# A change to a kernel

A Trainium2 kernel in raw Bass. Each change is traced through the code before it is run; then its result is given, and at the end why.

## The inputs

From the reference program:

~~~python
D_MODEL = 1024
BATCH = 1
SEQ = 256
DEPTH = 2
DEC_BATCH = 1
DEC_SEQ = 256
PAST_LEN = 128
N_MIXERS = 2
N_A_LAYERS = (DEPTH + 1) // 2
N_B_LAYERS = DEPTH // 2
N_HEADS = 4
HEAD_DIM = D_MODEL // N_HEADS
CHUNK = 128
N_GATE_COLS = 4 * N_HEADS
M_INIT = -1e30
HEAD_NORM_EPS = 1e-6
CONV_W = 3
N_EXPERTS = 16
N_GROUPS = 4
EXPERTS_PER_GROUP = N_EXPERTS // N_GROUPS
TOP_K = 2
D_EXPERT = 256
LN_EPS = 1e-5
ALPHA = (2.0 * DEPTH) ** 0.25
BETA = (8.0 * DEPTH) ** -0.25
kernel_name = "hybrid_mlstm_shortconv_grouped_moe_encoder"
F32 = jnp.float32
_drawn_inputs = setup_inputs
def setup_inputs(seed: int = 0) -> dict:
    key = jax.random.key(seed)
    ks = jax.random.split(key, 20)
    d = D_MODEL
    i_bias = _normal(ks[5], (N_A_LAYERS, 2, N_HEADS), 0.1)
    f_bias = jnp.linspace(3.0, 6.0, N_HEADS, dtype=F32)[None, None, :] + _normal(ks[6], (N_A_LAYERS, 2, N_HEADS), 0.1)
    b_gate = jnp.stack([i_bias, f_bias], axis=2).reshape(N_A_LAYERS, N_GATE_COLS)
    return {
        "x_prompt": _normal(ks[0], (BATCH, SEQ, d), 1.0),
        "x_sample": _normal(ks[1], (DEC_BATCH, DEC_SEQ, d), 1.0),
        "router_w": _normal(ks[2], (d, N_EXPERTS), d ** -0.5),
        "router_b": _normal(ks[3], (N_EXPERTS,), 0.01),
        "mlstm_w_in": _normal(ks[4], (N_A_LAYERS, d, 4 * d + N_GATE_COLS), d ** -0.5),
        "mlstm_b_gate": b_gate,
        "mlstm_norm_g": 1.0 + _normal(ks[7], (N_A_LAYERS, d), 0.02),
        "mlstm_w_out": _normal(ks[8], (N_A_LAYERS, d, d), BETA * d ** -0.5),
        "conv_w_in": _normal(ks[9], (N_B_LAYERS, d, 3 * d), d ** -0.5),
        "conv_w": _normal(ks[10], (N_B_LAYERS, CONV_W, d), CONV_W ** -0.5),
        "conv_w_out": _normal(ks[11], (N_B_LAYERS, d, d), BETA * d ** -0.5),
        "ln1_g": 1.0 + _normal(ks[12], (DEPTH, d), 0.02),
        "ln1_b": _normal(ks[13], (DEPTH, d), 0.02),
        "moe_w_gu": _normal(ks[14], (DEPTH, N_EXPERTS, d, 2 * D_EXPERT), d ** -0.5),
        "moe_w_down": _normal(ks[15], (DEPTH, N_EXPERTS, D_EXPERT, d), BETA * D_EXPERT ** -0.5),
        "ln2_g": 1.0 + _normal(ks[16], (DEPTH, d), 0.02),
        "ln2_b": _normal(ks[17], (DEPTH, d), 0.02),
    }
def setup_inputs(seed=0):
    import zlib
    import numpy as np
    out = dict(_drawn_inputs(seed))
    spreads = {}
    factors = {}
    for name, (base, spread) in spreads.items():
        noise = np.random.default_rng([zlib.crc32(name.encode()), seed]).standard_normal(out[name].shape)
        drawn = base * np.exp(spread * noise) if base else spread * noise
        out[name] = __import__('jax').numpy.asarray(drawn.astype(out[name].dtype))
    for name, factor in factors.items():
        out[name] = (out[name] * factor).astype(out[name].dtype)
    return out
~~~

## The kernel

This version passes the check below. Parts that the changes do not touch are left out, as marked.

~~~python
from contextlib import ExitStack
import concourse.bass as bass
from concourse import mybir
ALU = mybir.AluOpType
ACT = mybir.ActivationFunctionType
AX = mybir.AxisListType
F32 = mybir.dt.float32
F32R = mybir.dt.float32r
I32 = mybir.dt.int32
U32 = mybir.dt.uint32
P = 128
NO_ROW = 2048.0
# ... lines 13 to 15 left out
        self.engine, self.sem, self.n, self.turn = engine, sem, 0, 0
# ... lines 17 to 19 left out
    def wait(self, but=0):
        self.engine.wait_ge(self.sem, self.turn + self.n - but)
    def loop(self, turn, per_turn):
        self.turn, self.before, self.per_turn = turn * per_turn, self.n, per_turn
# ... lines 24 to 26 left out
def trunk(nc, gate_cols, router_cols, x_prompt, x_sample, router_w, router_b, mlstm_w_in, mlstm_b_gate, mlstm_norm_g, mlstm_w_out,
          conv_w_in, conv_w, conv_w_out, ln1_g, ln1_b, moe_w_gu, moe_w_down, ln2_g, ln2_b,
          y_prompt, y_sample, PLACES=P):
    S = x_prompt.shape[1]
    D = x_prompt.shape[2]
    T = 2 * S
    NT = T // P
    KC = D // P
# ... lines 35 to 38 left out
    HD = D // NH
# ... lines 40 to 45 left out
    assert (S, D, NT, KC, NH, HD, FE) == (256, 1024, 4, 8, 4, 256, 256)
# ... lines 47 to 53 left out
    before = []
# ... lines 55 to 60 left out
    with ctx:
# ... lines 62 to 70 left out
        ln_g = sb("ln_g", [P, D])
        ln_b = sb("ln_b", [P, D])
# ... lines 73 to 75 left out
        earlier = sb("earlier", [P, P], F32R)
# ... lines 77 to 88 left out
        eps_ln = sb("eps_ln", [P, 1])
# ... lines 90 to 97 left out
        mean_var = sb("mean_var", [P, NT, 2])
        std = sb("std", [P, NT])
# ... lines 100 to 122 left out
        ps = ctx.enter_context(nc.psum_tensor("ps", [P, 8, 512], F32))
        x_dram = [nc.dram_tensor(f"x_of_experts_{n}", (T, D), F32, kind="Internal").ap() for n in range(2)]
        m_dram = nc.dram_tensor("running_maxima", (NH, 2 * T), F32, kind="Internal").ap()
        y_dram = [nc.dram_tensor(f"expert_out_{n}", (2 * T, D), F32, kind="Internal").ap() for n in range(2)]
        def raw(slot):
            return arena[:, slot * UNIT:(slot + 1) * UNIT]
# ... lines 129 to 173 left out
        y_back = [raw(slot).rearrange("p (k d) -> p k d", k=2) for slot in (8, 9, 10, 11)]
# ... lines 175 to 179 left out
        zeros = ln_b[:, 2 * S:D]
# ... lines 181 to 225 left out
        s_stat = sem("norm_stats_ready")
        s_std = sem("norm_std_ready")
# ... lines 228 to 251 left out
        s_ysum = sem("results_summed")
# ... lines 253 to 282 left out
        s_dve = sem("vector_steps")
# ... lines 284 to 300 left out
        def wait_x(eng, call, t):
            if t < NT - 1:
                eng.wait_ge(s_xr, (NT - 1) * call + t + 1)
            else:
                eng.wait_ge(s_xr3, call + 1)
        block = ctx.enter_context(nc.Block())
        @block.sync
        def _(sp):
# ... lines 309 to 311 left out
            def load(slot, src, k):
                sp.dma_start(raw(slot).rearrange("p (k n) -> p k n", k=k), src).then_inc(s_raw[slot], 16)
# ... lines 314 to 320 left out
            for part, half in GROUPS:
                for kh in range(2):
                    if u >= RING1:
                        sp.wait_ge(s_lo, u - RING1 + 1)
                    load(u % RING1, rows4(w_in, 4 * kh, part * D + half * CG), 4)
# ... lines 326 to 333 left out
            def stores(call, targets, source, sem):
                for t in range(NT):
                    wait_x(sp, call, t)
# ... lines 337 to 370 left out
            def late_loads(layer):
# ... lines 372 to 374 left out
                with sp.If(n > PLACES):
# ... lines 376 to 379 left out
                    for r in range(1, ROUNDS):
                        with sp.Fori(0, E) as e:
# ... lines 382 to 384 left out
                            for k in range(2):
                                sp.dma_start(raw(9 + k).rearrange("p (k n) -> p k n", k=4), rows4(gu, 4 * k, 0)
                                             ).then_inc(L["w"], 16)
                            sp.dma_start(raw(8).rearrange("p (k n) -> p k n", k=2),
# ... lines 389 to 415 left out
            order = [(cw_in, part * D + half * CG) for half in range(2) for part in (1, 2, 0)]
# ... lines 417 to 439 left out
        def _(pe):
# ... lines 441 to 510 left out
            def first_tile_sum(layer):
# ... lines 512 to 520 left out
                for half in range(2):
                    place_rows(0, half, last_hot, (last_hi, last_lo), True).then_inc(s_ysum, 1)
            def tile_sum(layer, t, halves=(0, 1)):
                pe.wait_ge(s_ax, NT * layer + t + 1)
                for half in halves:
# ... lines 526 to 529 left out
                    place_rows(t, half, last_hot, (last_hi, last_lo), True).then_inc(s_ysum, 1)
# ... lines 531 to 733 left out
            def experts(layer):
# ... lines 735 to 780 left out
                def down(e, j, turn, left):
# ... lines 782 to 787 left out
                    def part(a, w, first, last):
                        for half in range(2):
                            for k in range(2):
                                at = slice(k * D + half * CG, k * D + (half + 1) * CG)
# ... lines 792 to 836 left out
            def late_experts(layer, n):
                L = late[layer]
                with pe.If(n > PLACES):
# ... lines 840 to 843 left out
                    for r in range(1, ROUNDS):
# ... lines 845 to 850 left out
                        with pe.Fori(0, E) as e:
# ... lines 852 to 859 left out
                            for k in range(KC):
                                ins = pe.matmul(ps[:, 2, :], late_xT[:, k, :],
                                                raw(9 + k // 4)[:, (k % 4) * CG:(k % 4 + 1) * CG],
# ... lines 863 to 870 left out
                            for half in range(2):
                                for k in range(2):
                                    ins = pe.matmul(ps[:, 5 + half, :], h_T[:, 0, k, :],
                                                    raw(8)[:, k * D + half * CG:k * D + (half + 1) * CG],
# ... lines 875 to 931 left out
            tile_sum(0, 3, (1,))
            pe.wait_ge(s_lo, SPLIT_CONV + 1)
            request_remainder(0)
            request_rounded(1)
            conv_T(2)
            conv_T(3)
            request_remainder(1)
            pe.wait_ge(s_xtl, 24)
            second_request(0)
            second_request(1)
            for half in range(2):
                for g in range(3):
                    for kh in range(2):
                        if half == 0 and g == 0:
                            continue
                        pe.wait_ge(s_lo, half * 6 + (SPLIT_CONV + 2 * g + kh + 1))
                        wait = nothing
                        if kh == 0 and half == 1 and g < 2:
                            wait = lambda c, g=g: pe.wait_ge(s_hev, 4 + 4 * g + (c + 1))
                        if kh == 0 and g == 2:
                            wait = lambda c: pe.wait_ge(s_cev, half * 4 + (c + 1))
                        unit_features(kh, kh, 4 * ((3 * half + g) % 2), wait, kh == 1)
            def chunks_ready(kh, t):
                if t == 0:
                    pe.wait_ge(s_glx, 4 * (kh + 1))
                if kh == 0:
                    pe.wait_ge(s_hev, 12 + t + 1)
            out_projection(1, SPLIT_CONV + 12, chunks_ready)
            router(1)
            late_experts(1, experts(1))
            first_tile_sum(1)
            open_last(1)
            for t in range(1, NT):
                tile_sum(1, t)
        @block.scalar
        def _(act):
            def unit_hi(n, slot, loaded, parity):
                act.wait_ge(s_raw[slot], loaded)
                act.wait_ge(s_hl, n + 1)
                act.activation(w_hi[:, parity, :], raw(slot), ACT.Copy).then_inc(s_hi, 1)
            def halves_hi(stage, tiles=range(NT)):
                for t in tiles:
                    for half in range(2):
                        act.wait_ge(s_tr, 8 * stage + 2 * t + half + 1)
                        bank = 4 * half + t if stage < 3 else 2 * t + half
                        act.activation(xt_hi[:, 4 * half:4 * half + 4, t * P:(t + 1) * P],
# ... lines 978 to 985 stand in the diff
                    if t >= 2 and half == 0:
                        act.wait_ge(s_lg, NT * layer + t - 1)
                    act.activation(zT[:, t % 2, 4 * half:4 * half + 4, :],
                                   ps[:, 4 * half + t, :].rearrange("p (c s) -> p c s", c=4), ACT.Copy
                                   ).then_inc(s_za, 1)
                for t in range(NT - 1):
                    root(2 * layer, t)
                    evacuate(t, 0)
                    evacuate(t, 1)
                evacuate(3, 0)
                unit_hi(SPLIT0[layer], 0, raw_count(1 + 2 * layer, 0), 0)
                evacuate(3, 1)
                root(2 * layer, 3)
                act.activation(warm[:, layer, 0:1], eps_ln[:, :], ACT.Exp)
                act.wait_ge(s_rsoft, 2 * layer + 1)
                act.activation(r_prob, r_log, ACT.Exp).then_inc(s_rsoft, 1)
                unit_hi(SPLIT0[layer] + 1, 1, raw_count(1 + 2 * layer, 1), 1)
            halves_hi(0, range(2))
            act.wait_ge(s_par, 16)
            act.activation(gate_w_hi[:, :, :], gate_w[:, :, :], ACT.Copy).then_inc(s_act, 1)
            halves_hi(0, range(2, NT))
            for u in range(2):
                unit_hi(u, u, raw_count(0, u), u)
            act.wait_ge(s_soft, 1)
            act.activation(rows_l, rows_l, ACT.Exp).then_inc(s_soft, 1)
            act.wait_ge(s_soft, 2)
            act.activation(rows_l, rows_l, ACT.Ln, bias=1.0).then_inc(s_soft, 1)
            def evacuate(G, c):
                part, half = GROUPS[G]
                wait_bank(act, G, 2 * G + 1, c)
                bank = ps[:, c, :]
                if part == 0:
                    act.activation(qT[:, half * 4 + c, :], bank, ACT.Copy).then_inc(s_free, 1)
                elif part == 1:
                    act.activation(kT[:, half * 4 + c, :], bank, ACT.Copy, scale=HD ** -0.5).then_inc(s_free, 1)
                elif part == 2:
                    act.activation(v_ext[:, c, 2 * half:2 * half + 2, 0:HD],
                                   bank.rearrange("p (h d) -> p h d", h=2), ACT.Copy).then_inc(s_free, 1)
                else:
                    act.activation(o_sig[:, c, half * CG:(half + 1) * CG], bank, ACT.Sigmoid).then_inc(s_free, 1)
            def head_exp(i):
                act.wait_ge(s_e, i + 1)
                act.activation(exps[:, i % 2, :], exps[:, i % 2, :], ACT.Exp).then_inc(s_exp, 1)
            def forward_scale(i):
                h, b = HEADS[i]
                act.wait_ge(s_rec, i + 1)
                for it in range(2):
                    act.activation(qT[:, 2 * h + it, b * S:(b + 1) * S], ps[:, 4 + it, 0:HD], ACT.Copy,
                                   scale=den_rec[:, i, it:it + 1]).then_inc(s_fwd, 1)
            def head_root(half):
                act.wait_ge(s_hh, 4 * half + 4)
                act.activation(head_std[:, 4 * half:4 * half + 4, :], head_mv[:, 4 * half:4 * half + 4, :, 1], ACT.Sqrt,
                               bias=eps_head[:, :]).then_inc(s_hstd, 1)
# ... lines 1039 to 1070 left out
            for u in range(16):
                if u:
                    unit_hi(u + 1, (u + 1) % RING1, raw_count(0, u + 1), (u + 1) % 2)
                if u == 4:
                    act.wait_ge(s_cols, 1)
                    act.activation(exp_neg_m[:, :, :, :], cols[:, 1], ACT.Exp, scale=-1.0).then_inc(s_em, 1)
# ... lines 1077 to 1086 left out
            def residual_in_bank(t):
                return act.activation(ps[:, 2 * t:2 * t + 2, :], x_back[:, t, :].rearrange("p (b n) -> p b n", b=2),
                                      ACT.Copy, scale=ALPHA if t < 2 else 1.0)
            def residual_scaled(t):
                return act.activation(x_back[:, t, :], x_back[:, t, :], ACT.Copy, scale=ALPHA)
# ... lines 1092 to 1101 left out
            def experts(layer):
# ... lines 1103 to 1115 left out
                def down_hi(e, j, turn):
# ... lines 1117 to 1121 left out
                    act.activation(dn_hi, raw(3 * j + 2), ACT.Copy).then_inc(s_dhi, 1)
                def last_down_hi():
                    act.wait_ge(s_raw[11], raw_count(1 + 2 * layer, 11, 3))
                    act.wait_ge(s_hl, SPLIT0[layer] + 2 * E - 1 + HL_CREDIT)
                    act.activation(w_hi[:, 0, :], raw(11), ACT.Copy).then_inc(s_dhi, 1)
                def result_read(e, j):
# ... lines 1128 to 1132 left out
                    act.activation(ye[:, j % 2, :], ps[:, 5:7, :].rearrange("p b n -> p (b n)"), ACT.Copy,
                                   scale=gate_slot[:, e:e + 1]).then_inc(s_ye, 1)
                def near_result_hi():
                    act.wait_ge(s_dn, E - 2 + (c0 + 1))
                    for half in range(2):
                        act.activation(near_hi[:, 2 * half:2 * half + 2, :],
                                       ps[:, 5 + half, :].rearrange("p (c n) -> p c n", c=2), ACT.Copy,
                                       scale=gate_slot[:, E - 2:E - 1]).then_inc(s_lhi, 1)
                def last_result_hi():
                    act.wait_ge(s_dn, E - 1 + (c0 + 1))
                    for half in range(2):
                        act.activation(last_hi[:, 2 * half:2 * half + 2, :],
                                       ps[:, 5 + half, :].rearrange("p (c n) -> p c n", c=2), ACT.Copy,
                                       scale=gate_slot[:, E - 1:E]).then_inc(s_lhi, 1)
# ... lines 1147 to 1169 left out
                act.activation(warm[:, layer, 1:2], eps_ln[:, :], ACT.Silu)
                gathered_hi(0, 0)
                units(1, 1, 0, 0)
                gathered_hi(1, 1)
                silu(0, 0)
                units(1, 1, 0, 1)
                down_hi(0, 0, 0)
                for e in range(E - 1):
                    step(e, e % 4, e // 4, E - e)
                act.wait_ge(s_routed, layer + 1)
                n = act.value_load(most[0:1, 0:1], min_val=0, max_val=T)
                residual_scaled(3).then_inc(s_xs, 1)
                step(E - 1, 3, 3, 1)
                return n
            def late_experts(layer, n):
                L = late[layer]
                with act.If(n > PLACES):
                    act.wait_ge(s_sca[0], scattered[0] * (layer + 1))
                    for r in range(1, ROUNDS):
                        with act.Fori(0, E) as e:
                            n = e + ((r - 1) * E + 1)
                            act.wait_ge(L["tr"], n)
                            act.activation(late_xT.rearrange("p c s -> p (c s)"),
                                           ps[:, 0:2, :].rearrange("p b n -> p (b n)"), ACT.Copy).then_inc(L["xt"], 1)
                            act.wait_ge(L["gu"], n)
                            act.activation(silu_g[:, 0, :], ps[:, 2, 0:FE], ACT.Silu).then_inc(L["silu"], 1)
                            act.wait_ge(L["htr"], n)
                            act.activation(h_T[:, 0].rearrange("p k s -> p (k s)"), ps[:, 4, 0:2 * P], ACT.Copy
                                           ).then_inc(L["ht"], 1)
                            act.wait_ge(L["dn"], n)
                            act.activation(ye[:, 0, :], ps[:, 5:7, :].rearrange("p b n -> p (b n)"), ACT.Copy,
                                           scale=gate_cur[:, 0:1]).then_inc(L["ye"], 1)
                            act.wait_ge(L["sca"], n * 16)
                    act.wait_ge(L["tr"], E * (ROUNDS - 1) + 1)
                    for t in range(2):
                        residual_in_bank(t).then_inc(L["xt"], 1)
                    act.wait_ge(L["y"], 16 * 5)
                    for t in range(2, NT):
                        residual_scaled(t).then_inc(L["xt"], 1)
                    act.wait_ge(L["ys"], 3)
            late_experts(0, experts(0))
            act.activation(warm[:, 0, 2:3], eps_ln[:, :], ACT.Sqrt)
            root(1, 0)
            last_residuals(0)
            root(1, 1)
            halves_hi(3, (0,))
# ... lines 1216 to 1223 stand in the diff
            def g_hi(c):
                act.activation(xt_hi[:, c, :], g_T[:, c, :], ACT.Copy).then_inc(s_ghx, 1)
            for half in range(2):
                conv_hi(6 * half + 2)
                conv_hi(6 * half + 3)
                for c in range(4):
                    wait_bank(act, half * 3 + 10, half * 6 + (SPLIT_CONV + 1), c)
                    act.activation(c_T[:, c, :], ps[:, 4 * half + c, :], ACT.Copy).then_inc(s_cev, 1)
                conv_hi(6 * half + 4)
                conv_hi(6 * half + 5)
                conv_hi(6 * half + 6)
                if half == 0:
                    conv_hi(7)
            act.wait_ge(s_hev, 12)
            act.wait_ge(s_hl, SPLIT_CONV + 11 + HL_CREDIT)
            for c in range(4):
                g_hi(c)
            act.wait_ge(s_hl, SPLIT_CONV + 12 + HL_CREDIT)
            for c in range(4, KC):
                act.wait_ge(s_hev, 16 + c - 3)
                g_hi(c)
            for n in (13, 14, 15):
                unit_hi(SPLIT_CONV + n, n % RING2, raw_count(2, n), n % 2)
            mixer_norm(1)
            late_experts(1, experts(1))
# ... lines 1249 to 1256 stand in the diff
            def do(ins):
                step_done(ins)
                step_done.wait()
            def unit_lo(n, slot, parity):
                dve.wait_ge(s_hi, n + 1)
                dve.tensor_tensor(w_lo[:, parity, :], raw(slot), w_hi[:, parity, :].bitcast(F32), ALU.subtract
                                  ).then_inc(s_lo, 1)
            def half_lo(stage, t):
                for half in range(2):
                    dve.wait_ge(s_xth, 8 * min(stage, 2) + 2 * t + half + 1)
                    hb = xt_hi[:, 4 * half:4 * half + 4, t * P:(t + 1) * P]
                    bank = 4 * half + t if stage < 3 else 2 * t + half
                    dve.tensor_tensor(xt_lo[:, 4 * half:4 * half + 4, t * P:(t + 1) * P],
                                      ps[:, bank, :].rearrange("p (c s) -> p c s", c=4),
                                      hb.bitcast(F32), ALU.subtract).then_inc(s_xtl, 1)
            def expert_norm(call):
                layer = call // 2
                def halves(a):
                    return a.rearrange("p (b n) -> p b n", b=2)
                def total(t):
                    return ps[:, 2 * t:2 * t + 2, :]
                def stat(t):
                    for hf in range(2):
                        dve.wait_ge(s_ysum, 2 * NT * layer + 2 * t + hf + 1)
                        step_done(dve.bn_stats(stats[:, t, hf, :], total(t)[:, hf, :]))
                    step_done.wait()
                    dve.bn_aggr(mean_var[:, t, :], stats[:, t, :, :].rearrange("p a b -> p (a b)")
                                ).then_inc(s_stat, 1)
# ... lines 1285 to 1294 stand in the diff
                                             in1=ln_b[:, :], op0=ALU.mult, op1=ALU.add
                                             ).then_inc(s_xr if t < NT - 1 else s_xr3, 1)
                stat(0)
                scale_and_shift(0)
                stat(1)
                scale_and_shift(1)
                if call == 1:
                    half_lo(3, 0)
# ... lines 1303 to 1309 stand in the diff
                    half_lo(3, 3)
                    dve.wait_ge(s_plo, 2)
                    dve.engine_nop().then_inc(s_lo, 1)
            dve.engine_nop().then_inc(s_hl, HL_CREDIT)
            dve.engine_nop().then_inc(s_free, BANK_CREDIT)
            dve.engine_nop().then_inc(s_hev, 4)
            dve.memset(v_ext[:, :, :, HD:VW], 1.0).then_inc(s_dve, 1)
            step_done.n += 1
            half_lo(0, 0)
            half_lo(0, 1)
            dve.wait_ge(s_act, 1)
            dve.tensor_tensor(gate_w_lo[:, :, :], gate_w[:, :, :], gate_w_hi[:, :, :].bitcast(F32), ALU.subtract
                              ).then_inc(s_small, 1)
            half_lo(0, 2)
            half_lo(0, 3)
            for u in range(2):
                unit_lo(u, u, u)
            dve.wait_ge(s_gmm, 1)
            dve.wait_ge(s_gbl, 16)
            dve.tensor_scalar(gates_T, ps[0:16, 4, :], gate_b[:, :], None, ALU.add).then_inc(s_gb, 1)
            dve.wait_ge(s_rows, 64)
            dve.scalar_tensor_tensor(out=rows_l, in0=rows_f, scalar=-1.0, in1=rows_f, op0=ALU.mult, op1=ALU.min
                                     ).then_inc(s_soft, 1)
            dve.wait_ge(s_soft, 3)
            do(dve.scalar_tensor_tensor(out=rows_f, in0=rows_f, scalar=0.0, in1=rows_l, op0=ALU.min,
                                        op1=ALU.subtract))
            unit_lo(2, 2, 0)
            def along(rows, r, b):
                part = rows[:, r, b * S:(b + 1) * S]
                return part[:, ::-1] if r else part
            for r in range(2):
                for b in range(2):
                    step_done(dve.tensor_tensor_scan(along(rows_c, r, b), along(rows_f, r, b), along(rows_f, r, b),
                                                     0.0, ALU.add, ALU.bypass))
            step_done.wait()
            do(dve.tensor_tensor(rows_a, rows_i, rows_c, ALU.subtract))
            for r in range(2):
                for b in range(2):
                    step_done(dve.tensor_tensor_scan(along(rows_m, r, b), along(rows_a, r, b), along(rows_a, r, b),
                                                     NEG, ALU.max, ALU.bypass))
            step_done.wait()
            do(dve.tensor_tensor(rows_i, rows_c, rows_m, ALU.add))
            dve.tensor_scalar(rows_l, rows_m, -1.0, None, ALU.mult).then_inc(s_rowsd, 1)
            spread = ps[:, 6, 0:4 * E].rearrange("p (n e) -> p n e", n=4)
            def router_weights():
                dve.wait_ge(s_nct, 1)
                dve.tensor_copy(norm_cols[:, :, :].rearrange("p n c -> p (n c)"), ps[:, 7, 0:4 * KC]
# ... lines 1357 to 1359 left out
                do(dve.tensor_tensor(rout_gb, rout_w[:, :, :].unsqueeze(1).to_broadcast([P, 4, KC, E]),
                                     norm_cols[:, :, :].unsqueeze(3).to_broadcast([P, 4, KC, E]), ALU.mult))
                dve.tensor_reduce(rout_sums[:, :, :], rout_gb.rearrange("p n c e -> p n e c"), AX.X, ALU.add
                                  ).then_inc(s_rsum, 1)
            def router_weights_centred():
                dve.wait_ge(s_nct, 2)
                for n in range(2):
                    dve.scalar_tensor_tensor(out=rout_c[:, n, :, :],
                                             in0=spread[:, n, :].unsqueeze(1).to_broadcast([P, KC, E]),
                                             scalar=-1.0 / D, in1=rout_gb[:, n, :, :], op0=ALU.mult, op1=ALU.add)
                dve.tensor_tensor(rout_const[:, :, :], spread[:, 2:4, :],
                                  rout_b[:, :].unsqueeze(1).to_broadcast([P, 2, E]), ALU.add).then_inc(s_rc, 1)
            def head_exponents(i):
# ... lines 1373 to 1381 left out
                for out, most_of, col, mask in (
# ... lines 1383 to 1386 left out
                    ins = dve.scalar_tensor_tensor(out=out, in0=most_of, scalar=col, in1=mask, op0=ALU.add,
                                                   op1=ALU.min)
                ins.then_inc(s_e, 1)
            def head_weights(i):
# ... lines 1391 to 1395 left out
                for at, n, sc in ((0, 256, 0), (256, 128, 384), (384, 128, 0), (512, 256, 256)):
                    ins = dve.tensor_tensor(w[:, at:at + n], s[:, sc:sc + n], x[:, at:at + n], ALU.mult)
                ins.then_inc(s_p, 1)
            def head_out(i):
# ... lines 1400 to 1404 left out
                do(dve.scalar_tensor_tensor(out=den_rt, in0=d, scalar=-1.0,
                                            in1=exp_neg_m[:, :, 2 * b:2 * b + 2, h], op0=ALU.mult, op1=ALU.max))
# ... lines 1407 to 1410 left out
                for it in range(2):
                    dve.wait_ge(s_fwd, 2 * i + it + 1)
                    ins = dve.scalar_tensor_tensor(out=out[it], in0=ps[:, 6 + it, 0:HD],
                                                   scalar=den_rec[:, i, 2 + it:3 + it], in1=out[it],
                                                   op0=ALU.mult, op1=ALU.add)
# ... lines 1416 to 1424 left out
            def half_out(half, t):
# ... lines 1426 to 1430 left out
                for n in range(2):
                    h, i = 2 * half + n, 4 * half + 2 * b + n
                    part = qT[:, 2 * h + it, b * S:(b + 1) * S]
                    step_done(dve.tensor_scalar(part, part, head_mv[:, i, it, 0:1], head_rstd[:, i, it:it + 1],
                                                ALU.subtract, ALU.mult))
# ... lines 1436 to 1438 left out
                dve.tensor_tensor(o, o, qT[:, 4 * half + it:4 * half + 4:2, b * S:(b + 1) * S], ALU.mult
                                  ).then_inc(s_y, 1)
            def heads_lo(half, t):
                dve.wait_ge(s_xth, 8 + NT * half + t + 1)
                hb = xt_hi[:, 4 * half:4 * half + 4, t * P:(t + 1) * P]
                dve.tensor_tensor(xt_lo[:, 4 * half:4 * half + 4, t * P:(t + 1) * P],
                                  ps[:, 4 + t, :].rearrange("p (c s) -> p c s", c=4), hb.bitcast(F32), ALU.subtract
# ... lines 1446 to 1460 left out
                        head_weights(4 + i)
                        if i < 3:
                            head_exponents(5 + i)
                    if i < 4 and step == 2:
                        head_out(4 + i)
                if c == 1:
                    unit_lo(u + 1, (u + 1) % RING1, (u + 1) % 2)
                if u == 14:
                    half_out(0, c)
                if u == 15 and c in (1, 2):
                    heads_lo(0, 2 * c - 2)
                    heads_lo(0, 2 * c - 1)
            for u in range(2, 16):
                if u == 6:
                    head_exponents(0)
                for c in range(4):
                    beside_input(u, c)
                if u == 2:
                    router_weights()
                if u == 3:
                    router_weights_centred()
                    dve.wait_ge(s_nct, 3)
                    dve.tensor_copy(cols[:, :, :, :, :].rearrange("p a r t h -> p (a r t h)"), ps[:, 5, 0:64]
                                    ).then_inc(s_cols, 1)
                    dve.wait_ge(s_cols, 1)
            for t in range(NT):
                half_out(1, t)
            heads_lo(1, 0)
            heads_lo(1, 1)
            unit_lo(17, 17 % RING1, 1)
            heads_lo(1, 2)
            heads_lo(1, 3)
            def mixer_norm(layer, group, unit, slots):
                call = 2 * layer
                def summed(t, half):
                    wait_bank(dve, group + half, unit + 2 * half + 1, t)
                    if call == 0 and half == 0:
                        dve.wait_ge(s_res, 16 * NT)
                    part = z[:, t, half * CG:(half + 1) * CG]
                    dve.scalar_tensor_tensor(out=part, in0=part, scalar=ALPHA, in1=ps[:, 4 * half + t, :],
                                             op0=ALU.mult, op1=ALU.add).then_inc(s_sum, 1)
                    dve.wait_ge(s_sum, 2 * NT * layer + NT * half + t + 1)
                    step_done(dve.bn_stats(stats[:, t, half, :], part))
                def centred(t):
                    step_done.wait()
                    dve.bn_aggr(mean_var[:, t, :], stats[:, t, :, :].rearrange("p a b -> p (a b)")
# ... lines 1507 to 1513 stand in the diff
                    do(dve.reciprocal(rstd[:, t:t + 1], std[:, t:t + 1]))
                def scaled(t):
                    dve.scalar_tensor_tensor(out=zn[:, t, :], in0=zn[:, t, :], scalar=rstd[:, t:t + 1],
                                             in1=ln_b[:, :], op0=ALU.mult, op1=ALU.add
                                             ).then_inc(s_xr if t < NT - 1 else s_xr3, 1)
                unit_lo(unit + 2, slots[0], 0)
                for t in range(NT):
                    summed(t, 0)
                unit_lo(unit + 3, slots[1], 1)
                for t in range(NT):
                    summed(t, 1)
                    centred(t)
                    scaled(t)
                wide = lambda a, n: a.unsqueeze(2).to_broadcast(list(a.shape) + [n])
                per_token = lambda a: a.rearrange("p (t e) -> p t e", t=NT)
                dve.wait_ge(s_lg, NT * (layer + 1))
                do(dve.tensor_tensor(per_token(r_log), ps[:, 0:NT, 0:E], wide(rstd[:, :], E), ALU.mult))
                do(dve.tensor_tensor(per_token(r_log), per_token(r_log),
                                     rout_const[:, layer, :].unsqueeze(1).to_broadcast([P, NT, E]), ALU.add))
                do(dve.tensor_reduce(r_one[:, :], per_token(r_log), AX.X, ALU.max))
                dve.tensor_tensor(per_token(r_log), per_token(r_log), wide(r_one[:, :], E), ALU.subtract
                                  ).then_inc(s_rsoft, 1)
            def by_expert(out, of_token):
                shape = [P, 2 * NT, E, 2]
                return dve.tensor_tensor(
                    out[:, :, :, :],
                    top[:, :, :, :].rearrange("p k t e -> p (k t) e").unsqueeze(3).to_broadcast(shape),
                    of_token[:, :, :, :].rearrange("p k t c -> p (k t) c").bitcast(F32).unsqueeze(2).to_broadcast(
                        shape), ALU.mult)
            def choose(layer):
                wide = lambda a, n: a.unsqueeze(2).to_broadcast(list(a.shape) + [n])
                groups = lambda a: a.rearrange("p (g e) -> p g e", e=GE)
                in_order = group_first[:, :].unsqueeze(1).to_broadcast([P, NT * NG, GE])
                dve.wait_ge(s_rsoft, 2 * layer + 2)
                g = groups(r_prob)
                step_done(dve.tensor_tensor(r_big, g[:, :, 0:2], g[:, :, 2:4], ALU.max))
                step_done(dve.tensor_tensor(r_small, g[:, :, 0:2], g[:, :, 2:4], ALU.min))
                step_done.wait(but=1)
                step_done(dve.tensor_tensor(r_first, r_big[:, :, 0], r_big[:, :, 1], ALU.max))
                step_done(dve.tensor_tensor(r_middle, r_big[:, :, 0], r_big[:, :, 1], ALU.min))
                step_done.wait(but=2)
                step_done(dve.tensor_tensor(r_low, r_small[:, :, 0], r_small[:, :, 1], ALU.max))
                step_done.wait(but=2)
                step_done(dve.tensor_tensor(groups(r_key), g, wide(r_first, GE), ALU.is_equal))
                step_done.wait(but=1)
                step_done(dve.tensor_tensor(r_second, r_middle, r_low, ALU.max))
                step_done.wait(but=1)
                step_done(dve.tensor_tensor(groups(r_key), groups(r_key), in_order, ALU.mult))
                step_done.wait(but=1)
                step_done(dve.tensor_tensor(r_score, r_first, r_second, ALU.add))
# ... lines 1564 to 1574 left out
                step_done(dve.scalar_tensor_tensor(out=r_log, in0=r_tops[:, 0, :], scalar=-4.0, in1=r_prob,
                                                   op0=ALU.mult, op1=ALU.add))
                step_done.wait(but=1)
                step_done(dve.tensor_tensor(r_gkey.rearrange("p (t g) -> p t g", t=NT),
                                            r_gkey.rearrange("p (t g) -> p t g", t=NT),
                                            group_first[:, :].unsqueeze(1).to_broadcast([P, NT, NG]), ALU.mult))
# ... lines 1581 to 1585 left out
                step_done(dve.tensor_tensor(groups(r_key), groups(r_key), in_order, ALU.mult))
# ... lines 1587 to 1593 left out
                step_done(dve.tensor_tensor(r_gated[:, 0, :], r_first, r_group, ALU.mult))
                step_done(dve.tensor_tensor(r_gated[:, 1, :], r_second, r_group, ALU.mult))
# ... lines 1596 to 1598 left out
                step_done(dve.tensor_reduce(top_value[:, :, :].rearrange("p k t -> p (k t)"),
                                            r_gated.rearrange("p k (t g) -> p (k t) g", t=NT), AX.X, ALU.add))
                step_done.wait(but=1)
                for k in range(2):
                    step_done(dve.tensor_tensor(groups(top[:, k].rearrange("p t e -> p (t e)")),
                                                groups(r_tops[:, k, :]), wide(r_group, GE), ALU.mult))
                step_done.wait()
                dve.tensor_tensor(chosen, top[:, 0], top[:, 1], ALU.add).then_inc(s_chosen, 1)
# ... lines 1607 to 1609 left out
                step_done(dve.scalar_tensor_tensor(out=r_rank, in0=rank, scalar=1.0,
                                                   in1=top[:, :, :, :].rearrange("p k t e -> p k (t e)"),
                                                   op0=ALU.add, op1=ALU.mult))
                step_done.wait()
                do(dve.tensor_reduce(place[:, :, :].rearrange("p k t -> p (k t)"),
                                     r_rank.rearrange("p k (t e) -> p (k t) e", t=NT), AX.X, ALU.add))
# ... lines 1616 to 1622 left out
                dve.tensor_scalar(rows_of[:, :, :], ps[:, 7, 0:2 * E].rearrange("p (e c) -> p e c", c=2), NO_ROW,
                                  None, ALU.add).then_inc(s_ix, 1)
                step_done(dve.tensor_copy(last_token[:, :], ps[:, 7, 2 * (E - 2):2 * E:2]))
                do(dve.tensor_tensor(r_one[:, :], top_value[:, 0, :], top_value[:, 1, :], ALU.add))
                do(dve.reciprocal(r_one[:, :], r_one[:, :]))
                do(dve.tensor_tensor(gate_of[:, :, :], top_value[:, :, :],
                                     r_one[:, :].unsqueeze(1).to_broadcast([P, 2, NT]), ALU.mult))
                do(dve.tensor_copy(shares[:, :, :, 0], gate_of[:, :, :]))
                do(dve.tensor_tensor(shares[:, :, :, 1], gate_of[:, :, :], shares[:, :, :, 0].bitcast(F32),
                                     ALU.subtract))
                by_expert(gates, shares).then_inc(s_gv, 1)
                dve.wait_ge(s_rmm, 3 * layer + 3)
                dve.tensor_reduce(gate_slot[:, :], ps[:, 7, 2 * E:4 * E].rearrange("p (e c) -> p e c", c=2), AX.X,
                                  ALU.add).then_inc(s_gs, 1)
            def experts(layer):
                c0 = E * layer
                def gathered_lo(e, j):
                    dve.wait_ge(s_ghi, e + (c0 + 1))
                    dve.tensor_tensor(xe_lo[:, j % 2, :, :], ps[:, 0:2, :].rearrange("p b (c s) -> p (b c) s", c=4),
                                      xe_hi[:, j % 2, :, :].bitcast(F32), ALU.subtract).then_inc(s_glo, 1)
                def hidden(e, j):
# ... lines 1644 to 1646 left out
                    dve.tensor_tensor(h_tok[:, j % 2, :], ps[:, 2 + j % 2, FE:2 * FE], silu_g[:, j % 2, :], ALU.mult
# ... lines 1648 to 1650 left out
                def down_lo(e, j):
                    dve.wait_ge(s_dhi, e + (c0 + 1))
                    hi, lo = (dn_hi, dn_lo) if e < E - 1 else (w_hi[:, 0, :], w_lo[:, 0, :])
                    dve.tensor_tensor(lo, raw(3 * j + 2), hi.bitcast(F32), ALU.subtract).then_inc(s_dlo, 1)
                def hidden_lo(e):
                    dve.wait_ge(s_ht, e + (c0 + 1))
                    dve.tensor_tensor(h_lo[:, :, :].rearrange("p k s -> p (k s)"), ps[:, 4, 0:2 * P],
                                      h_hi[:, :, :].rearrange("p k s -> p (k s)").bitcast(F32), ALU.subtract
# ... lines 1659 to 1676 left out
                def token_rows(hot, n):
                    for t in range(NT):
                        ins = dve.tensor_scalar(hot[t], lane_no[:, :], P * t - 1 - NO_ROW, last_token[:, n:n + 1],
                                                ALU.add, ALU.is_equal)
                    ins.then_inc(s_lhot, 1)
                def result_lo(n, half, hi, lo):
                    at = slice(2 * half, 2 * half + 2)
                    dve.wait_ge(s_lhi, 4 * layer + 2 * n + half + 1)
                    dve.scalar_tensor_tensor(out=lo[:, at, :], in0=ps[:, 5 + half, :].rearrange("p (c n) -> p c n", c=2),
                                             scalar=gate_slot[:, E - 2 + n:E - 1 + n], in1=hi[:, at, :].bitcast(F32),
                                             op0=ALU.mult, op1=ALU.subtract).then_inc(s_llo, 1)
# ... lines 1688 to 1716 left out
            def add_results():
                return dve.tensor_tensor(y_back[0][:, 0, :], y_back[0][:, 0, :], y_back[0][:, 1, :], ALU.add)
            def late_experts(layer, n):
                L = late[layer]
                with dve.If(n > PLACES):
# ... lines 1722 to 1726 left out
                    for r in range(1, ROUNDS):
                        for m in range(2 * NT):
                            ins = dve.tensor_scalar(late_hot[m], place_no[:, :], float(r * PLACES),
                                                    place[:, m // NT, m % NT:m % NT + 1], ALU.add, ALU.is_equal)
                        ins.then_inc(L["oh"], 1)
                        dve.wait_ge(L["gm"], r)
                        dve.tensor_scalar(rows_of[:, :, :], ps[:, 7, 0:2 * E].rearrange("p (e c) -> p e c", c=2),
                                          NO_ROW, None, ALU.add).then_inc(L["tab"], 1)
                        dve.tensor_reduce(gate_slot[:, :], ps[:, 7, 2 * E:4 * E].rearrange("p (e c) -> p e c", c=2),
                                          AX.X, ALU.add).then_inc(L["tab"], 1)
                        dve.wait_ge(L["tab"], 2 * r)
                        with dve.Fori(0, E) as e:
# ... lines 1739 to 1742 left out
                            dve.tensor_tensor(h_tok[:, 0, :], ps[:, 2, FE:2 * FE], silu_g[:, 0, :], ALU.mult
# ... lines 1744 to 1754 left out
            def g_lo(c):
                dve.wait_ge(s_ghx, c + 1)
                dve.tensor_tensor(xt_lo[:, c, :], g_T[:, c, :], xt_hi[:, c, :].bitcast(F32), ALU.subtract
                                  ).then_inc(s_glx, 1)
            for half in range(2):
# ... lines 1760 to 1762 left out
                for c in range(4):
                    wait_bank(dve, group + 1, half * 6 + (SPLIT_CONV + 3), c)
                    dve.wait_ge(s_cev, half * 4 + (c + 1))
                    dve.tensor_tensor(u_T[:, c, :], ps[:, 4 * (1 - half) + c, :], c_T[:, c, :], ALU.mult
                                      ).then_inc(s_hev, 1)
                dve.wait_ge(s_hev, half * 8 + 8)
                for c in range(4):
# ... lines 1770 to 1772 left out
                    do(dve.tensor_scalar(o2, u2, tap(1), None, ALU.mult))
                    do(dve.scalar_tensor_tensor(out=o2[:, :, 1:S], in0=u2[:, :, 0:S - 1], scalar=tap(0),
                                                in1=o2[:, :, 1:S], op0=ALU.mult, op1=ALU.add))
                    do(dve.scalar_tensor_tensor(out=o2[:, :, 0:S - 1], in0=u2[:, :, 1:S], scalar=tap(2),
                                                in1=o2[:, :, 0:S - 1], op0=ALU.mult, op1=ALU.add))
# ... lines 1778 to 1781 left out
                for c in range(4):
                    wait_bank(dve, group + 2, half * 6 + (SPLIT_CONV + 5), c)
                    dve.tensor_tensor(g_T[:, 4 * half + c, :], ps[:, 4 * half + c, :], conv_T[:, c, :], ALU.mult
# ... lines 1785 to 1796 left out
        def _(pool):
# ... lines 1798 to 1800 left out
            def spread(row):
                return row.rearrange("(o n) -> o n", o=1).to_broadcast([P, D])
# ... lines 1803 to 1812 left out
            done(pool.memset(eps_ln[:, :], LN_EPS))
# ... lines 1814 to 1828 left out
            for k in range(2):
                done(pool.tensor_copy(facts[:, k, :, 0], token_no[:, :]))
                done(pool.tensor_scalar(facts[:, k, :, 1], token_no[:, :], float(T * k), None, ALU.add))
# ... lines 1832 to 1850 left out
            for layer in range(2):
                rows = y_dram[layer].rearrange("(p q) (b c) -> p (q b) c", p=P, c=D - 2 * S)
                for at in range(0, 16, 4):
                    pool.dma_start(rows[:, at:at + 4, :], zeros.unsqueeze(1).to_broadcast([P, 4, D - 2 * S])
# ... lines 1855 to 1863 left out
            for half in range(2):
                for t in range(NT):
                    pool.wait_ge(s_free, BANK_CREDIT + 24 + NT * half + t + 1)
                    o = o_sig[:, t, half * CG:(half + 1) * CG]
                    pool.tensor_tensor(o, o, ln_g[:, half * CG:(half + 1) * CG], ALU.mult).then_inc(s_og, 1)
            pool.wait_ge(s_og, 2 * NT)
            def norm_weights(call, g, b):
                pool.dma_start(ln_g[:, :], spread(g)).then_inc(s_lnp, 16)
                pool.dma_start(ln_b[:, :], spread(b)).then_inc(s_lnp, 16)
            def norm_end(call):
                for t in (NT - 2, NT - 1):
                    wait_x(pool, call, t)
            def conv_taps():
                pool.dma_start(conv_rows, conv_w[0].rearrange("w (c p) -> (w c) p", p=P)).then_inc(s_cwl, 16)
            def experts(layer):
# ... lines 1879 to 1907 left out
                def add_results(t):
                    return pool.tensor_tensor(y_back[t][:, 0, :], y_back[t][:, 0, :], y_back[t][:, 1, :], ALU.add)
                def results_onto_residual(k, t):
                    row = k * T + t * P
                    return pool.dma_start(x_back[:, t, :], target[row:row + P, :], accum_op=ALU.add)
# ... lines 1913 to 1956 left out
            def conv_remainder(half):
                at = slice(1024 * half, 1024 * (half + 1))
                pool.tensor_tensor(w_lo[:, 1, at], raw(1)[:, at], w_hi[:, 1, at].bitcast(F32), ALU.subtract
# ... lines 1960 to 1969 left out
            pool.wait_ge(s_ysum, 2 * NT)
# ... lines 1971 to 1977 left out
def kernel(**inputs):
# ... lines 1979 to 1990 left out
    D = inputs["router_w"].shape[0]
    small = {"gate_cols": inputs["mlstm_w_in"][0][:, 4 * D:], "router_cols": inputs["router_w"]}
    rows = []
    for name, a in small.items():
        a = np.ascontiguousarray(a.reshape(D // P, P, a.shape[1]).transpose(1, 0, 2))
# ... lines 1996 to 2000 left out
~~~

## The check

Each version is built for the chip and then run in the instruction-level simulator with its race detector on. The run must end, and the outputs must be finite and agree with the reference within bounds. A version can fail by a data race, a semaphore race, a deadlock, NaN or inf, wrong values, a read of memory that it has not written, or a refusal by the build. The simulator fills memory that was never written with NaN and refuses most reads of bytes that still belong to an earlier tile.

## Change 1, to the kernel above

~~~diff
--- before.py
+++ after.py
@@ -978,8 +978,21 @@
                                        ps[:, bank, :].rearrange("p (c s) -> p c s", c=4),
                                        ACT.Copy).then_inc(s_xth, 1)
             def root(call, t):
-                act.wait_ge(s_stat, NT * call + t + 1)
+                act.wait_ge(s_stat, NT * call + 2 * (call // 2) + t + 1)
                 act.activation(std[:, t:t + 1], mean_var[:, t, 1:2], ACT.Sqrt, bias=eps_ln[:, :]).then_inc(s_std, 1)
+            def tile_stats(call, t):
+                layer, n = call // 2, NT * call + 2 * (call // 2) + 2 * t - 2
+                total = ps[:, 2 * t:2 * t + 2, :]
+                unread = raw(8 + t).rearrange("p (a b n) -> p a b n", a=2, b=2)
+                act.wait_ge(s_ysum, 2 * NT * layer + 2 * t + 2)
+                act.activation(unread[:, 0], total, ACT.Identity, scale=-1.0 / D, accum_out=mean_var[:, t, 0:1]
+                               ).then_inc(s_stat, 1)
+                act.wait_ge(s_stat, n + 1)
+                act.activation(unread[:, 1], total, ACT.Square, bias=mean_var[:, t, 0:1], accum_out=mean_var[:, t, 1:2]
+                               ).then_inc(s_stat, 1)
+                act.wait_ge(s_stat, n + 2)
+                act.activation(std[:, t:t + 1], mean_var[:, t, 1:2], ACT.Sqrt, scale=1.0 / D, bias=eps_ln[:, :]
+                               ).then_inc(s_std, 1)
             def mixer_norm(layer):
                 def evacuate(t, half):
                     act.wait_ge(s_tr, 8 * (2 + 2 * layer) + 2 * t + half + 1)
@@ -1216,8 +1229,8 @@
             unit_hi(SPLIT_CONV, 0, raw_count(2, 0), 0)
             halves_hi(3, (1,))
             unit_hi(SPLIT_CONV + 1, 1, raw_count(2, 1), 1)
-            root(1, 2)
-            root(1, 3)
+            tile_stats(1, 2)
+            tile_stats(1, 3)
             halves_hi(3, (2, 3))
             def conv_hi(u):
                 unit_hi(SPLIT_CONV + u, u % RING2, raw_count(2, u), u % 2)
@@ -1249,8 +1262,9 @@
             act.activation(warm[:, 1, 2:3], eps_ln[:, :], ACT.Sqrt)
             root(3, 0)
             last_residuals(1)
-            for t in range(1, NT):
-                root(3, t)
+            root(3, 1)
+            for t in range(2, NT):
+                tile_stats(3, t)
         @block.vector
         def _(dve):
             step_done = Steps(dve, s_dve)
@@ -1285,10 +1299,10 @@
                 def scale_and_shift(t):
                     if t == 0:
                         dve.wait_ge(s_lnp, 16 + 32 * (call + 1))
-                    dve.wait_ge(s_stat, NT * call + t + 1)
+                    dve.wait_ge(s_stat, NT * call + 2 * layer + (t + 1 if t < 2 else 2 * t - 1))
                     step_done(dve.scalar_tensor_tensor(out=halves(z[:, t, :]), in0=total(t),
                                                        scalar=mean_var[:, t, 0:1], in1=halves(ln_g[:, :]),
-                                                       op0=ALU.subtract, op1=ALU.mult))
+                                                       op0=ALU.subtract if t < 2 else ALU.add, op1=ALU.mult))
                     dve.wait_ge(s_std, NT * call + t + 1)
                     do(dve.reciprocal(rstd[:, t:t + 1], std[:, t:t + 1]))
                     dve.scalar_tensor_tensor(out=z[:, t, :], in0=z[:, t, :], scalar=rstd[:, t:t + 1],
@@ -1303,7 +1317,6 @@
                     half_lo(3, 1)
                     unit_lo(SPLIT_CONV, 0, 0)
                 for t in range(2, NT):
-                    stat(t)
                     scale_and_shift(t)
                 if call == 1:
                     half_lo(3, 2)
@@ -1507,7 +1520,7 @@
                                 ).then_inc(s_stat, 1)
                     if t == 0:
                         dve.wait_ge(s_lnp, 16 + 32 * (call + 1))
-                    dve.wait_ge(s_stat, NT * call + t + 1)
+                    dve.wait_ge(s_stat, NT * call + 2 * (call // 2) + t + 1)
                     step_done(dve.scalar_tensor_tensor(out=zn[:, t, :], in0=z[:, t, :], scalar=mean_var[:, t, 0:1],
                                                        in1=ln_g[:, :], op0=ALU.subtract, op1=ALU.mult))
                     dve.wait_ge(s_std, NT * call + t + 1)
~~~

### Trace

1. Hunks in order.
   - Hunk 1 (ACT): `root` gets threshold `NT * call + 2 * (call // 2) + t + 1`. New `tile_stats(call, t)` reads PSUM banks 2t and 2t+1, writes scratch `raw(8 + t)`, `mean_var[:, t, 0:1]`, `mean_var[:, t, 1:2]` and `std`, and increments `s_stat` twice and `s_std` once.
   - Hunk 2: `root(1, 2)` and `root(1, 3)` become `tile_stats`.
   - Hunk 3: `root(3, 2)` and `root(3, 3)` become `tile_stats`.
   - Hunk 4 (DVE `scale_and_shift`): new `s_stat` threshold; `ALU.add` for t ≥ 2.
   - Hunk 5: `stat(t)` removed for t = 2, 3 on DVE.
   - Hunk 6: mixer threshold adjusted.

2. Count of `s_stat`. Call 0 has four `bn_aggr` increments, giving 1 to 4. Call 1 has DVE tiles 0 and 1 at 5 and 6, ACT tile 2 at 7 and 8, and tile 3 at 9 and 10. Call 2 gives 11 to 14. Call 3 gives 15, 16, then 17, 18, 19, 20.
   - `root(1, 1)`: 4 + 0 + 2 = 6. `root(2, 0)`: 8 + 2 + 1 = 11. `root(3, 1)`: 12 + 2 + 2 = 16. All match.
   - `tile_stats(1, 2)`: n = 4 + 0 + 4 - 2 = 6, waits 7 and 8. `tile_stats(1, 3)`: n = 8, waits 9 and 10. `tile_stats(3, 2)`: n = 12 + 2 + 4 - 2 = 16. `tile_stats(3, 3)`: n = 18. All match.
   - DVE `scale_and_shift`: call 1 waits 5, 6, 7, 9; call 3 waits 15, 16, 17, 19. The mixer at call 2 waits 11 to 14. The counts agree.

3. Can two engines' increments meet one wait? ACT passes `root(1, 1)` (value 6) before its own increment 7, so DVE's 5 and 6 are already in. ACT waits for 7 before issuing the instruction that gives 8, and for 8 before the Sqrt. DVE's first increment of call 2 (value 11) comes after `dve.wait_ge(s_std, NT * call + t + 1)` with value 8. That comes from a Sqrt that sits behind ACT's wait for 10. The same shape holds at call 3 through `root(3, 1)`. No ambiguity in the printed lines.

4. Numbers. Identity with `scale=-1.0 / D` accumulates -mean over 1024 elements. Square with that bias gives (x - mean)², and its accumulator is the sum. Sqrt with `scale=1.0 / D` and `bias=eps_ln` gives the standard deviation. DVE then adds the negative mean: x + (-mean). Tiles 0 and 1 keep `subtract` with `bn_aggr`'s positive mean. Values are right.

5. Readiness of the sums. `act.wait_ge(s_ysum, 2 * NT * layer + 2 * t + 2)` is 6 for t = 2 and 8 for t = 3 in layer 0, and 14 and 16 in layer 1, with two increments per tile. The removed `stat` took away DVE's own `s_ysum` waits, but DVE's wait for `s_stat` 7 follows an ACT instruction issued behind `s_ysum` 6. PE's writes are therefore ordered before DVE's read.

6. Could the moved wait close a cycle? Formerly ACT at `root(1, 3)` waited for a DVE `bn_aggr` that itself waited for `s_ysum` 8. Now ACT waits for 8 directly. This removes the DVE link from that chain and adds none to PE. DVE's waits on ACT for 7 and 9 come after `unit_lo(SPLIT_CONV, 0, 0)`, whose `s_hi` is issued earlier on ACT. No cycle.

7. Shapes and legality. `raw` rows hold 4 × 512 = 2048 fp32, so "p (a b n)" with a = 2, b = 2 gives n = 512, equal to `total` [P, 2, 512]. The output is SBUF and the input PSUM, which ScalarE may read. The Trainium skill's ScalarE page allows a pointer bias and an accumulator output.

8. Scratch `raw(10)` and `raw(11)`. These are `y_back[2]` and `y_back[3]`. ACT's and DVE's earlier `raw(11)` reads (`last_down_hi`, `down_lo`) feed results that PE has summed before `s_ysum`. The next loads into these slots are in lines left out, so their waits cannot be judged here. Reuse of `mean_var` at call 2 is behind DVE's `s_std` 8, after ACT's last read.

9. Who touches banks 4 and 5 once `s_stat` reaches 7? ACT executes:
   `act.wait_ge(s_stat, n + 1)` (7), then `act.activation(unread[:, 1], total, ACT.Square, ...)`, reading `ps[:, 4:6, :]`.
   DVE executes `dve.wait_ge(s_stat, ... 2 * t - 1)` (also 7), then the `scalar_tensor_tensor` with `in0=total(t)`, reading `ps[:, 4:6, :]`.
   Is there a wait between them? Square's increment gives 8, and DVE does not wait for 8 before this read; its next wait, `s_std`, stands after it. ACT has no wait on DVE between the two activations. The same wait value releases both, so neither is ordered with the other.

10. Are two reads harmless? For data they would be. The Trainium skill's PSUM page says that ScalarE and VectorE on the same bank and quadrant at once raise `PSUM_COLLISION`, reads against reads included, and that colliding readers mostly receive wrong values. Both operands cover all 128 partitions, so all four quadrants, and both walk bank 4 then bank 5 over 1024 elements. An accidental separation in time is implausible: the ACT stream takes about 0.83 ns per element and DVE about 1.04 ns, so each runs for roughly a microsecond after a common release.

11. Is it perhaps held back by DVE being late? DVE has finished `unit_lo(SPLIT_CONV, 0, 0)` when it reaches t = 2. If it is late in one tile, the same pattern recurs: t = 3 (value 9, banks 6 and 7), then call 3 with 17 and 19. At call 3 DVE has no `half_lo` work between tiles 1 and 2.

12. Does the earlier code share banks in this way? `half_lo` waits for `s_xth` of the bank that ACT has just read; `result_lo` waits for `s_lhi` per half; `gathered_lo` waits for `s_ghi`. The old `root` read only `mean_var` and `eps_ln` in SBUF, and `stat` and `scale_and_shift` were both on DVE. In those places each ACT read of a bank is followed by a wait before DVE's read. The new pair lacks it.

13. Weighing. Counts, values, `s_ysum` ordering and progress all close. The fault met first is in call 1, tile 2: ACT's Square and DVE's `scalar_tensor_tensor` read banks 4 and 5 unordered, released by the same `s_stat` 7. It repeats three more times. The forecast is a PSUM bank conflict; the remaining doubt is whether a read against a read is reported.

Verdict before the run: it fails with a data race (chance of passing: 14 in 100).

### Result

The version failed with a data race.

~~~text
PsumBankConflict: PSUM bank conflict (core 0): Activation READ(ps) and the earlier DVE READ(ps) both use PSUM bank 4, partitions 0-31, and nothing orders them: the earlier instruction is DVE instruction #437 and engine Activation is only synchronized with DVE instructions through #431.
Prior Instruction I-7618 : DVE TensorScalarPtr wait:S[norm_stats_ready]>=7 out=[dt.float32@arena_set+26656:[[28704, 128], [1, 1024]]] in=[dt.float32@ps_set+2048:[[4096, 128], [1, 1024]], dt.float32@mean_var_set+4:[[8, 128], [1, 1]], dt.float32@ln_g_set:[[1024, 128], [1, 1024]]] op0=AluOpType.add reverse0=False op1=AluOpType.mult reverse1=False apply_transpose=False is_tensor_scalar_addr=False is_scalar_tensor_tensor=True is_tensor_tensor_scan=False negate_second_output=False  update:S[vector_steps]++1
Current Instruction I-6135 : ACT Activation wait:S[norm_stats_ready]>=7 out=[dt.float32@arena_set+21504:[[28704, 128], [1, 1024]], dt.float32@mean_var_set+5:[[8, 128], [1, 1]]] in=[dt.float32@ps_set+2048:[[4096, 128], [1, 1024]], dt.float32@mean_var_set+4:[[8, 128], [1, 1]], 1, 0] func=ActivationFunctionType.Square  update:S[norm_stats_ready]++1
~~~

## Trying a fix

Step 9 of the trace found it: I-7618 (DVE) and I-6135 (ACT Square) both start on `norm_stats_ready` >= 7 and read bank 4. Call 1 tile 3 and call 3 share the threshold `2 * t - 1`. DVE must wait for Square's increment, `2 * t`.

~~~diff
--- before.py
+++ after.py
@@ -1300,5 +1300,5 @@
                     if t == 0:
                         dve.wait_ge(s_lnp, 16 + 32 * (call + 1))
-                    dve.wait_ge(s_stat, NT * call + 2 * layer + (t + 1 if t < 2 else 2 * t - 1))
+                    dve.wait_ge(s_stat, NT * call + 2 * layer + (t + 1 if t < 2 else 2 * t))
                     step_done(dve.scalar_tensor_tensor(out=halves(z[:, t, :]), in0=total(t),
                                                        scalar=mean_var[:, t, 0:1], in1=halves(ln_g[:, :]),
~~~

DVE now waits for 8, 10, 18 and 20, so each Square has finished with its banks before the DVE read. ACT needs nothing from DVE between Identity and Square, so no cycle arises, and later increments follow ACT's own waits for those counts. The remaining risk is a second fault hidden so far: scratch in `raw(10)` and `raw(11)` may meet loads whose waits are left out. Chance of passing: 80 in 100.

The patched version passed the check.

The run confirms that waiting for the Square's increment ends the conflict at all four tiles, and the fault that the forecast feared in `raw(10)` and `raw(11)`, a guess at left-out lines, did not show; the patched version was not run on a chip. The patch cures the fault. It gives up the overlap of DVE's shift with the Square on the same tile, and keeps the statistics on ACT.

## Why change 1 failed

The deciding rule is in the message and on the PSUM page of the Trainium skill: two engines may not use one bank and quadrant at once, read against read included. That page measures error 1004 and mostly wrong read data on trn2, so a chip would meet the fault too if the two reads overlap (not run). Before the change DVE made both the statistics and the shift, and ACT's `root` read only SBUF.

The trace in hindsight. The forecast was right. Step 9 decided it, and step 10 supplied the read-against-read rule. The open doubt in step 13, whether such a pair is reported, is settled by "Activation READ(ps) and the earlier DVE READ(ps)". Step 8 left open the later loads into `raw(10)` and `raw(11)`. The patched version keeps that scratch, so the check found no fault there. The same pass supports the increments and the ACT waits of step 2 and the arithmetic of step 4, since the repair changes only DVE's `s_stat` waits for tiles 2 and 3 (7, 9, 17 and 19 become 8, 10, 18 and 20). The repeats at tile 3 and in call 3 follow from the printed lines, but the failing run stopped at the first conflict.

To carry over. When a reduction over a PSUM tile moves from VectorE to ScalarE, check that every ScalarE read and VectorE read of one bank and quadrant are ordered, in either direction, because two reads also conflict. Here VectorE has to wait for the last ScalarE read, not merely for the value it needs.
